# A change to a kernel

A Trainium2 kernel in Tile for eight cores. Each change is traced through the code before it is run; then its result is given, and at the end why.

## The inputs

From the reference program:

~~~python
D_MODEL = 1024
BATCH = 1
SEQ = 256
DEPTH = 2
HEAD_DIM = 64
D_MIX = D_MODEL
RET_HEADS = D_MIX // 4 // HEAD_DIM
RET_W = RET_HEADS * HEAD_DIM
SWA_HEADS = D_MIX // 2 // HEAD_DIM
SWA_KV_HEADS = 2
SWA_GROUP = SWA_HEADS // SWA_KV_HEADS
SWA_W = SWA_HEADS * HEAD_DIM
SWA_KV_W = SWA_KV_HEADS * HEAD_DIM
CONV_CH = D_MIX - RET_W - SWA_W
CONV_GROUPS = 4
CONV_GROUP_DIM = CONV_CH // CONV_GROUPS
CONV_WIDTH = 31
WINDOW = 128
BLOCK = 128
RET_CHUNK = 128
ROPE_THETA = 500000.0
ROPE_DIM = HEAD_DIM // 4
RET_ROPE_THETA = 10000.0
D_FF = 256 * ((8 * D_MODEL // 3 + 255) // 256)
N_EXPERTS = 8
TOP_K = 2
D_FF_EXPERT = 7 * D_MODEL // 2
EPS = 1e-6
NEG_INF = -1e30
N_DENSE = (DEPTH + 1) // 2
N_MOE = DEPTH // 2
D_IN = 4 * RET_W + SWA_W + 2 * SWA_KV_W + 2 * CONV_CH
SPLITS = [RET_W, 2 * RET_W, 3 * RET_W, 4 * RET_W, 4 * RET_W + SWA_W,
          4 * RET_W + SWA_W + SWA_KV_W, 4 * RET_W + SWA_W + 2 * SWA_KV_W]
_drawn_inputs = setup_float32
def setup_float32(seed: int = 0) -> dict:
    key = jax.random.key(0)
    ks = jax.random.split(key, 24)
    f32 = jnp.float32
    def nrm(k, shape, scale):
        return jax.random.normal(k, shape, f32) * scale
    return {
        "x": nrm(ks[0], (BATCH, SEQ, D_MODEL), 1.0),
        "norm_mix_g": 1.0 + nrm(ks[1], (DEPTH, D_MODEL), 0.02),
        "w_in": nrm(ks[2], (DEPTH, D_MODEL, D_IN), D_MODEL ** -0.5),
        "ret_gn_g": 1.0 + nrm(ks[3], (DEPTH, RET_W), 0.02),
        "attn_sinks": nrm(ks[4], (DEPTH, SWA_HEADS), 0.5),
        "conv_dw_w": nrm(ks[5], (DEPTH, CONV_WIDTH, CONV_CH), CONV_WIDTH ** -0.5),
        "conv_dw_b": nrm(ks[6], (DEPTH, CONV_CH), 0.02),
        "conv_ln_g": 1.0 + nrm(ks[7], (DEPTH, CONV_CH), 0.02),
        "conv_ln_b": nrm(ks[8], (DEPTH, CONV_CH), 0.02),
        "conv_pw_w": nrm(ks[9], (DEPTH, CONV_GROUPS, CONV_GROUP_DIM, CONV_GROUP_DIM), CONV_GROUP_DIM ** -0.5),
        "w_out": nrm(ks[10], (DEPTH, D_MIX, D_MODEL), D_MIX ** -0.5),
        "norm_ffn_g": 1.0 + nrm(ks[11], (DEPTH, D_MODEL), 0.02),
        "ffn_w_gate": nrm(ks[12], (N_DENSE, D_MODEL, D_FF), D_MODEL ** -0.5),
        "ffn_w_up": nrm(ks[13], (N_DENSE, D_MODEL, D_FF), D_MODEL ** -0.5),
        "ffn_w_down": nrm(ks[14], (N_DENSE, D_FF, D_MODEL), D_FF ** -0.5),
        "moe_router": nrm(ks[15], (N_MOE, D_MODEL, N_EXPERTS), D_MODEL ** -0.5),
        "moe_w_gate": nrm(ks[16], (N_MOE, N_EXPERTS, D_MODEL, D_FF_EXPERT), D_MODEL ** -0.5),
        "moe_w_up": nrm(ks[17], (N_MOE, N_EXPERTS, D_MODEL, D_FF_EXPERT), D_MODEL ** -0.5),
        "moe_w_down": nrm(ks[18], (N_MOE, N_EXPERTS, D_FF_EXPERT, D_MODEL), D_FF_EXPERT ** -0.5),
        "final_norm_g": 1.0 + nrm(ks[19], (D_MODEL,), 0.02),
    }
def setup_float32(seed=0):
    import zlib
    import numpy as np
    out = dict(_drawn_inputs(seed))
    spreads = {}
    factors = {'ret_gn_g': 13.156,
     'attn_sinks': 8.801,
     'conv_ln_b': 3.444,
     'final_norm_g': 22.808,
     'conv_dw_b': 2.795,
     'conv_ln_g': 4.72,
     'norm_ffn_g': 3.585}
    for name, (base, spread) in spreads.items():
        noise = np.random.default_rng([zlib.crc32(name.encode()), seed]).standard_normal(out[name].shape)
        drawn = base * np.exp(spread * noise) if base else spread * noise
        out[name] = __import__('jax').numpy.asarray(drawn.astype(out[name].dtype))
    for name, factor in factors.items():
        out[name] = (out[name] * factor).astype(out[name].dtype)
    return out
def setup_inputs():
    return {k: jnp.asarray(v).astype(jnp.bfloat16) for k, v in setup_float32(0).items()}
~~~

## The kernel

This version passes the check below.

~~~python
import numpy as np
import concourse.bass as bass
from concourse import mybir
BF = mybir.dt.bfloat16
F32 = mybir.dt.float32
F16 = mybir.dt.float16
ALU = mybir.AluOpType
ACT = mybir.ActivationFunctionType
AX = mybir.AxisListType
CORES = ("core_a", "core_b", "hbm")
GROUPS = [list(range(8))]
WARM = 7
EPS = 1e-6
DH = 64
FFL = 352
FE = 3584
def input_shard_spec():
    return {
        "moe_w_gate": (None, CORES, None, None),
        "moe_w_up": (None, CORES, None, None),
        "moe_w_down": (None, CORES, None, None),
        "ffn_w_gate": (None, None, CORES),
        "ffn_w_up": (None, None, CORES),
        "ffn_w_down": (None, CORES, None),
    }
def _rope(theta, rot, half):
    inv = 1.0 / (theta ** (np.arange(half, dtype=np.float64) / half))
    ang = np.arange(256, dtype=np.float64)[None, :] * inv[:, None]
    c = np.ones((DH, 256))
    s = np.zeros((DH, 256))
    c[:half], c[half:rot] = np.cos(ang), np.cos(ang)
    s[:half], s[half:rot] = -np.sin(ang), np.sin(ang)
    return c, s
def _constants():
    cr, sr = _rope(10000.0, 64, 32)
    cs, ss = _rope(500000.0, 16, 8)
    cos = np.concatenate([cr, cs], 0)
    sin = np.concatenate([sr, ss], 0)
    perm = np.zeros((128, 128))
    for d in range(64):
        perm[(d + 32) % 64, d] = 1.0
        perm[64 + ((d + 8) % 16 if d < 16 else d), 64 + d] = 1.0
    p = np.arange(128)
    decay = np.zeros((4, 128, 256))
    for h in range(4):
        lg = np.log(1.0 - 2.0 ** (-5.0 - h))
        rel = np.arange(256)[None, :] - p[:, None]
        decay[h] = np.where(rel >= 0, np.exp(np.maximum(rel, 0) * lg) / 8, 0.0)
    mask = np.zeros((128, 256))
    mask[:, :128] = np.where(p[None, :] > p[:, None], 0.0, -8e30)
    mask[:, 128:] = np.where(p[None, :] <= p[:, None], 0.0, -8e30)
    upper = (p[:, None] < p[None, :]).astype(np.float64)
    rev = np.zeros((128, 32))
    for s in range(31):
        rev[30 - s, s] = 1.0
    jmask = np.zeros((128, 32))
    seli = np.zeros((128, 32))
    for j in range(4):
        jmask[32 * j:32 * j + 32, j::4] = 0.5
        seli[32 * j:32 * j + 32] = np.eye(32)
    iota = np.broadcast_to(np.arange(128)[None, :], (128, 128))
    bfc = np.concatenate([np.eye(128), perm, mask[:, 128:], mask, upper, rev, jmask, seli, iota, np.ones((128, 128))], 1)
    rot = np.concatenate([cos, perm @ sin], 1)
    decay = np.concatenate([decay, decay[:, :, :128]], 2)
    return bfc.astype(mybir.dt.np(BF)), rot.astype(np.float32), decay.astype(np.float32)
def kernel(tc, ins, outs):
    nc = tc.nc
    out = outs[0]
    bfc_np, rot_np, decay_np = _constants()
    bfc_d = nc.inline_tensor(bfc_np, name="c_bf")
    rot_d = nc.inline_tensor(rot_np, name="c_rot")
    decay_d = nc.inline_tensor(decay_np, name="c_decay")
    eid_d = nc.inline_tensor(np.arange(8, dtype=np.float32).reshape(8, 1), name="c_eid")
    pid = nc.sync.partition_id()
    gid = nc.gpsimd.partition_id()
    par = pid % 2
    head = pid // 2
    kvh = pid // 4
    from contextlib import ExitStack
    es = ExitStack()
    with es:
        const = es.enter_context(tc.sbuf_pool(name="const", bufs=1))
        big = es.enter_context(tc.sbuf_pool(name="big", bufs=1))
        keep = es.enter_context(tc.sbuf_pool(name="keep", bufs=1))
        psum = es.enter_context(tc.psum_pool(name="psum", bufs=8))
        early = ExitStack()
        work = two = early.enter_context(tc.sbuf_pool(name="early", bufs=1))
        def bank(shape, dt=F32, name="bank"):
            return psum.tile(shape, dt, tag="bank", name=name)
        def after(dma, gate):
            tc.add_manual_dep(dma.ins, gate.ins.name, mybir.DependencyInfo(mybir.DependencyClass.Sync, mybir.DependencyReason.DATA), reason="load pacing")
        def order(later, first):
            tc.add_manual_dep(later.ins, first.ins.name, mybir.DependencyInfo(mybir.DependencyClass.NoSync, mybir.DependencyReason.DATA), reason="issue order")
        def chain(*ins_):
            for a, b in zip(ins_, ins_[1:]):
                order(b, a)
        NB = bfc_np.shape[1]
        permf = const.tile([128, 128], F32, name="permf")
        cb = const.tile([128, NB], BF, name="cb")
        rot = const.tile([128, 512], F32, name="rot")
        decay = const.tile([128, 384], F32, name="decay")
        xin = work.tile([128, 2, 1024], BF, name="xin")
        xv = ins["x"][0].rearrange("(n p) d -> p n d", p=128)
        nc.sync.dma_start(out=xin[:, 0, :], in_=xv[:, 0, :])
        nc.scalar.dma_start(out=cb[:, 0:128], in_=bfc_d[:, 0:128])
        nc.sync.dma_start(out=xin[:, 1, :], in_=xv[:, 1, :])
        g8 = const.tile([8, 128], BF, name="g8")
        nc.scalar.dma_start(out=g8[:], in_=ins["norm_mix_g"][0].rearrange("(k p) -> k p", p=128))
        def load_win(l, gate=None):
            w = two.tile([128, 8, 480], BF, name="win", bufs=2)
            src = ins["w_in"][l].rearrange("(k p) c -> p k c", p=128)
            with nc.allow_non_contiguous_dma(reason="column shards"):
                def put(o, n, off):
                    d = nc.sync.dma_start(out=w[:, :, o:o + n], in_=src[:, :, bass.ds(off, n)])
                    if gate is not None:
                        after(d, gate)
                put(416, 32, pid * 32 + 1792)
                put(448, 32, pid * 32 + 2048)
                put(0, 64, head * 64)
                put(64, 64, pid * 64 + 1024)
                put(128, 64, head * 64 + 256)
                put(192, 64, kvh * 64 + 1536)
                put(320, 64, kvh * 64 + 1664)
                put(256, 32, pid * 32 + 512)
                put(288, 32, (pid + 1 - par * 2) * 32 + 512)
                put(384, 32, pid * 32 + 768)
            return w
        win = [load_win(0), None]
        nc.sync.dma_start(out=rot[:], in_=rot_d[:, :])
        nc.sync.dma_start(out=cb[:, 128:NB], in_=bfc_d[:, 128:NB])
        nc.sync.dma_start(out=decay[:], in_=decay_d[bass.ds(head, 1), :, :].rearrange("h p c -> (h p) c"))
        xsh = work.tile([128, 2, 128], BF, name="xsh")
        ident = cb[:, 0:128]
        perm = cb[:, 128:256]
        mask = cb[:, 256:640]
        upper = cb[:, 640:768]
        rev = cb[:, 768:800]
        jmask = cb[:, 800:832]
        seli = cb[:, 832:864]
        iota = cb[:, 864:992]
        ones = cb[:, 992:1120]
        cos, sin = rot[:, 0:256], rot[:, 256:512]
        onesf = const.tile([128, 128], F32, name="onesf")
        nc.vector.memset(onesf[:], 1.0)
        wz = const.tile([128, 256], BF, name="wz")
        nc.vector.memset(wz[:], 0.0)
        wps = bank([128, 256], name="warm")
        for _ in range(16):
            nc.tensor.matmul(wps[:], lhsT=wz[:, 0:128], rhs=wz[:], start=True, stop=True)
        identf = const.tile([128, 128], F32, name="identf")
        nc.vector.tensor_copy(identf[:], ident)
        id16 = const.tile([128, 128], F16, name="id16")
        nc.vector.tensor_copy(id16[:], ident)
        perm16 = const.tile([128, 128], F16, name="perm16")
        perm_i = [nc.vector.tensor_copy(permf[:], perm), nc.vector.tensor_copy(perm16[:], perm)]
        mhalf = const.tile([128, 8], F32, name="mhalf")
        nc.vector.memset(mhalf[:], -0.5)
        def load_small(l, gate=None, pgate=None):
            p = {}
            def ld(eng, **kw):
                d = eng.dma_start(**kw)
                t = gate if eng is nc.sync else pgate
                if t is not None:
                    after(d, t)
            p["wcat"] = two.tile([128, 1024], F16, name="wcat", bufs=2)
            p["wst"] = two.tile([96, 1024], BF, name="wst")
            p["wo_cv"] = two.tile([64, 1024], BF, name="wo_cv", bufs=1)
            p["pw"] = two.tile([32, 64], BF, name="pw", bufs=2)
            p["dww"] = two.tile([31, 32], BF, name="dww", bufs=2)
            p["dwb"] = two.tile([1, 32], BF, name="dwb", bufs=2)
            p["par1"] = two.tile([128, 4], BF, name="par1", bufs=2)
            p["sk"] = two.tile([128, 1], BF, name="sk", bufs=2)
            nc.vector.memset(p["par1"][:], 0.0)
            with nc.allow_non_contiguous_dma(reason="small parameters"):
                g = nc.gpsimd
                ld(g, out=p["dww"][:], in_=ins["conv_dw_w"][l, :, bass.ds(gid * 32, 32)])
                ld(g, out=p["dwb"][:], in_=ins["conv_dw_b"][l:l + 1, bass.ds(gid * 32, 32)])
                ld(g, out=p["sk"][:], in_=ins["attn_sinks"][l:l + 1, bass.ds(gid, 1)].to_broadcast([128, 1]))
                ld(g, out=p["pw"][:], in_=ins["conv_pw_w"][l].rearrange("g c d -> (g c) d")[bass.ds(gid * 32, 32), :])
                ld(g, out=p["par1"][64:96, 0:1], in_=ins["ret_gn_g"][l, bass.ds(gid * 32, 32)].unsqueeze(1))
                ld(g, out=p["par1"][96:128, 1:2], in_=ins["conv_ln_g"][l, bass.ds(gid * 32, 32)].unsqueeze(1))
                ld(g, out=p["par1"][96:128, 2:3], in_=ins["conv_ln_b"][l, bass.ds(gid * 32, 32)].unsqueeze(1))
                ld(nc.sync, out=p["wst"][0:64, :], in_=ins["w_out"][l, bass.ds(pid * 64 + 256, 64), :])
                ld(nc.sync, out=p["wst"][64:96, :], in_=ins["w_out"][l, bass.ds(pid * 32, 32), :])
                ld(nc.sync, out=p["wo_cv"][:], in_=ins["w_out"][l, bass.ds(head * 64 + 768, 64), :])
            return p
        def prep_small(p, gate):
            order_ = []
            dw4 = two.tile([31, 4, 32], BF, name="dw4", bufs=2)
            order_.append(nc.vector.tensor_copy(dw4[:], p["dww"][:].unsqueeze(1).to_broadcast([31, 4, 32])))
            p["par"] = two.tile([128, 4], F32, name="par", bufs=2)
            p["parh"] = two.tile([128, 4], F32, name="parh", bufs=2)
            p["sink"] = two.tile([128, 1], F32, name="sink", bufs=2)
            p["nsink"] = two.tile([128, 1], F32, name="nsink", bufs=2)
            ps = bank([128, 32], name="dwp")
            p["dwp"] = nc.tensor.matmul(ps[:], lhsT=dw4[:].rearrange("p j c -> p (j c)"), rhs=rev[0:31, :], start=True, stop=True)
            w3 = two.tile([128, 32], F32, name="w3", bufs=2)
            nc.vector.tensor_tensor(w3[:], ps[:], jmask, op=ALU.mult)
            wv = two.tile([128, 8], F32, name="wv", bufs=2)
            nc.vector.tensor_reduce(wv[:], w3[:].rearrange("p (q j) -> p q j", j=4), axis=AX.X, op=ALU.add)
            p["dg"] = two.tile([128, 8, 32], F16, name="dg", bufs=2)
            nc.vector.tensor_tensor(p["dg"][:], wv[:].unsqueeze(2).to_broadcast([128, 8, 32]), seli.unsqueeze(1).to_broadcast([128, 8, 32]), op=ALU.mult)
            order_.append(nc.vector.tensor_copy(p["par"][:], p["par1"][:]))
            order_.append(nc.vector.tensor_scalar(p["parh"][:], p["par1"][:], 0.5, None, op0=ALU.mult))
            order_.append(nc.vector.tensor_copy(p["sink"][:], p["sk"][:]))
            order_.append(nc.vector.tensor_scalar(p["nsink"][:], p["sk"][:], -1.0, None, op0=ALU.mult))
            for o in order_:
                order(o, gate)
        def prep_wcat(p):
            nc.gpsimd.tensor_copy(p["wcat"][0:96, :], p["wst"][:])
            pt = bank([64, 32], BF, name="pwt")
            p["pwt"] = nc.tensor.transpose(pt[:], p["pw"][:], ident[0:32, 0:32])
            pwT = two.tile([64, 32], BF, name="pwT", bufs=2)
            nc.vector.tensor_copy(pwT[:], pt[:])
            for hh in range(2):
                pf = bank([128, 512], name="pwf")
                p["pf"] = nc.tensor.matmul(pf[96:128, :], lhsT=pwT[:], rhs=p["wo_cv"][:, hh * 512:(hh + 1) * 512], start=True, stop=True)
                nc.scalar.activation(p["wcat"][96:128, hh * 512:(hh + 1) * 512], pf[96:128, :], ACT.Copy, scale=0.5)
        def gcol(src):
            t = const.tile([128, 1], BF, name="gc%d" % len(gcols))
            tf = const.tile([128, 1], F32, name="gf%d" % len(gcols))
            with nc.allow_non_contiguous_dma(reason="gain column"):
                nc.sync.dma_start(out=t[:], in_=src.unsqueeze(1))
            gcol_i.append(nc.vector.tensor_copy(tf[:], t[:]))
            gcols.append(tf)
            return tf
        gcols = []
        gcol_i = []
        def rstd_chain(ssq):
            ms = keep.tile([128, 2], F32, name="ms")
            nc.vector.tensor_scalar(ms[:], ssq, 1.0 / 1024, EPS, op0=ALU.mult, op1=ALU.add)
            r = keep.tile([128, 2], F32, name="rstd")
            i = nc.gpsimd.tensor_tensor(r[:], ms[:], mhalf[:, 0:2], op=ALU.pow)
            return r, i
        def rstd_bcast(r):
            dg = two.tile([128, 2, 128], F32, name="rdiag")
            for n in range(2):
                i = nc.vector.tensor_scalar(dg[:, n, :], identf[:], r[:, n:n + 1], None, op0=ALU.mult)
            while perm_i:
                order(perm_i.pop(), i)
            ps = bank([128, 256], name="rb")
            nc.tensor.matmul(ps[:], lhsT=onesf[:], rhs=dg[:].rearrange("p n t -> p (n t)"), start=True, stop=True)
            rb = two.tile([128, 256], F32, name="rbs")
            nc.scalar.copy(rb[:], ps[:])
            return ps, rb
        def mixer(l, hT, r, p, lo=None):
            w = win[l]
            parts = [hT] if lo is None else [hT, lo]
            HP = F16 if lo is None else F32
            zc = bank([64, 256], name="zc")
            for k in range(8):
                nc.tensor.matmul(zc[:], lhsT=w[:, k, 416:480], rhs=hT[:, k, :], start=(k == 0), stop=(k == 7))
            zq = [bank([128, 256], name="zq%d" % a) for a in range(2)]
            for a in range(2):
                for k in range(8):
                    nc.tensor.matmul(zq[a][:], lhsT=w[:, k, a * 128:(a + 1) * 128], rhs=hT[:, k, :], start=(k == 0), stop=(lo is None and k == 7))
                if a == 0 and lo is None:
                    rbp, rb = rstd_bcast(r)
            if lo is not None:
                prep_small(p, last)
                for a in range(2):
                    for k in range(8):
                        i = nc.tensor.matmul(zq[a][:], lhsT=w[:, k, a * 128:(a + 1) * 128], rhs=lo[:, k, :], start=False, stop=(k == 7))
                    if a == 0:
                        rbp, rb = rstd_bcast(r)
            zv = [bank([128, 160], name="zv%d" % n) for n in range(2)]
            for n in range(2):
                for i, h in enumerate(parts):
                    for k in range(8):
                        vend = nc.tensor.matmul(zv[n][:], lhsT=h[:, k, n * 128:(n + 1) * 128], rhs=w[:, k, 256:416], start=(i + k == 0), stop=(h is parts[-1] and k == 7))
                        if l == 0 and n + i + k == 0:
                            order(vend, p["dwp"])
                if n == 0:
                    vend0 = vend
                    if l == 0:
                        prep_wcat(p)
            cosr = two.tile([128, 256], F32, name="cosr", tag="cosr")
            sinr = two.tile([128, 256], F32, name="sinr", tag="sinr")
            cga = two.tile([64, 256], F32, name="cga")
            cth = two.tile([32, 256], F32, name="cth")
            hs = two.tile([128, 288], F16, name="hs")
            nc.gpsimd.memset(hs[:, 0:36], 0.0)
            nc.vector.tensor_tensor(cga[:], zc[:], rb[0:64, :], op=ALU.mult)
            nc.scalar.activation(cth[:], cga[32:64, :], ACT.Tanh, scale=0.5)
            nc.vector.scalar_tensor_tensor(hs[0:32, 32:288], cth[:], 1.0, cga[0:32, :], op0=ALU.add, op1=ALU.mult)
            for j in range(1, 4):
                (nc.gpsimd if j == 3 else nc.vector).tensor_copy(hs[32 * j:32 * j + 32, 32 + j:288], hs[0:32, 32:288 - j])
            nc.vector.tensor_tensor(sinr[:], rbp[:], sin, op=ALU.mult)
            nc.vector.tensor_tensor(cosr[:], rbp[:], cos, op=ALU.mult)
            t1 = two.tile([128, 512], HP, name="t1_%d" % l, tag="t1")
            t2 = two.tile([128, 512], HP, name="t2_%d" % l, tag="t2")
            qk = two.tile([128, 512], HP, name="qk_%d" % l, tag="qk")
            for a in range(2):
                c = slice(a * 256, (a + 1) * 256)
                nc.vector.tensor_tensor(t2[:, c], zq[a][:], sinr[:], op=ALU.mult)
                nc.vector.tensor_tensor(t1[:, c], zq[a][:], cosr[:], op=ALU.mult)
                qp = bank([128, 256], name="qp")
                if lo is None:
                    i = nc.tensor.matmul(qp[:], lhsT=perm16[:], rhs=t2[:, c], start=True, stop=False)
                    order(i, vend)
                    nc.tensor.matmul(qp[:], lhsT=id16[:], rhs=t1[:, c], start=False, stop=True)
                    nc.scalar.copy(qk[:, c], qp[:])
                else:
                    i = nc.tensor.matmul(qp[:], lhsT=permf[:], rhs=t2[:, c], start=True, stop=True)
                    order(i, p["pf"] if a else vend0)
                    nc.vector.tensor_tensor(qk[:, c], t1[:, c], qp[:], op=ALU.add)
            cps = bank([128, 2, 32], name="cps")
            for n in range(2):
                nc.tensor.matmul(cps[:, n, :], lhsT=ones[0:1, :], rhs=p["dwb"][:], start=True, stop=False)
                for q in range(8):
                    o = 32 + 128 * n - 4 * q
                    nc.tensor.matmul(cps[:, n, :], lhsT=hs[:, o:o + 128], rhs=p["dg"][:, q, :], start=False, stop=(q == 7))
            cpay = two.tile([128, 12], F32, name="cpay")
            for n in range(2):
                nc.vector.bn_stats(cpay[:, 6 * n:6 * n + 6], cps[:, n, :])
            crec = two.tile([128, 8, 12], F32, name="crec")
            with tc.collective(replica_groups=GROUPS, shared_outs=[crec[:]], sems=1) as cc:
                (rs,) = cc.sems
                inc = cc.remote_dma_broadcast_einops(crec[:], cpay[:], remote_sem=rs, repeat="R p f -> S p R f")
                cc.wait_inc(rs, inc, acquire=[crec[:]])
            ss = bank([128, 384], name="ss")
            order(nc.tensor.matmul(ss[:], lhsT=ident, rhs=mask, start=True, stop=False), vend)
            nc.tensor.matmul(ss[:, 0:128], lhsT=qk[64:128, 0:128], rhs=qk[64:128, 256:384], start=False, stop=False)
            nc.tensor.matmul(ss[:, 128:384], lhsT=qk[64:128, 128:256], rhs=qk[64:128, 256:512], start=False, stop=True)
            st = bank([128, 384], name="st")
            nc.tensor.matmul(st[:, 0:256], lhsT=qk[0:64, 256:384], rhs=qk[0:64, 0:256], start=True, stop=True)
            nc.tensor.matmul(st[:, 256:384], lhsT=qk[0:64, 384:512], rhs=qk[0:64, 128:256], start=True, stop=True)
            vr = two.tile([128, 2, 64], HP, name="vr_%d" % l, tag="vr")
            vs = two.tile([128, 2, 96], F16, name="vs")
            gth = two.tile([128, 2, 32], F32, name="gth")
            for n in range(2):
                nc.scalar.activation(vr[:, n, :], zv[n][:, 0:64], ACT.Copy, scale=r[:, n:n + 1])
                nc.scalar.activation(vs[:, n, :], zv[n][:, 64:160], ACT.Copy, scale=r[:, n:n + 1])
            nc.scalar.activation(gth[:], vs[:, :, 64:96], ACT.Tanh, scale=0.5)
            mx = two.tile([128, 2], F32, name="mx")
            nm = two.tile([128, 2], F32, name="nm")
            rsum = two.tile([128, 2], F32, name="rsum")
            es_ = two.tile([128, 2], F32, name="es")
            pr = two.tile([128, 384], F16, name="pr")
            blk = (slice(0, 128), slice(128, 384))
            for n in range(2):
                nc.vector.tensor_reduce(mx[:, n:n + 1], ss[:, blk[n]], axis=AX.X, op=ALU.max)
            nmi = nc.vector.tensor_scalar(nm[:], mx[:], -0.125, p["nsink"][:], op0=ALU.mult, op1=ALU.min)
            for n in range(2):
                nc.scalar.activation(pr[:, blk[n]], ss[:, blk[n]], ACT.Exp, scale=0.125, bias=nm[:, n:n + 1], accum_out=rsum[:, n:n + 1])
            nc.scalar.activation(es_[:], nm[:], ACT.Exp, bias=p["sink"][:])
            sm = two.tile([128, 384], HP, name="sm_%d" % l, tag="sm")
            order(nc.vector.tensor_tensor(sm[:], st[:], decay[:], op=ALU.mult), nmi)
            ycat = two.tile([128, 256], F16, name="ycat")
            den = two.tile([128, 2], F32, name="den")
            deni = nc.vector.tensor_tensor(den[:], rsum[:], es_[:], op=ALU.add)
            p["den"] = nc.vector.reciprocal(den[:], den[:])
            pn = two.tile([128, 384], F16, name="pn")
            for n in range(2):
                pni = nc.vector.tensor_scalar(pn[:, blk[n]], pr[:, blk[n]], den[:, n:n + 1], None, op0=ALU.mult)
            ro = bank([128, 2, 64], name="ro")
            nc.tensor.matmul(ro[:, 0, :], lhsT=sm[:, 0:128], rhs=vr[:, 0, :], start=True, stop=True)
            nc.tensor.matmul(ro[:, 1, :], lhsT=sm[:, 128:256], rhs=vr[:, 0, :], start=True, stop=False)
            roe = nc.tensor.matmul(ro[:, 1, :], lhsT=sm[:, 256:384], rhs=vr[:, 1, :], start=False, stop=True)
            ptp = bank([128, 384], F16, name="ptp")
            for i in range(3):
                x = nc.tensor.transpose(ptp[:, i * 128:(i + 1) * 128], pn[:, i * 128:(i + 1) * 128], id16[:])
                order(x, roe)
            pT = two.tile([128, 384], F16, name="pT")
            nc.scalar.copy(pT[:], ptp[:])
            ot = bank([64, 256], name="ot")
            nc.tensor.matmul(ot[:], lhsT=vs[:, 0, 0:64], rhs=pT[:, 0:256], start=True, stop=False)
            nc.tensor.matmul(ot[:, 128:256], lhsT=vs[:, 1, 0:64], rhs=pT[:, 256:384], start=False, stop=True)
            nc.scalar.copy(ycat[0:64, :], ot[:])
            bst = two.tile([128, 2, 6], F32, name="bst")
            def norm(stats, name):
                mv = two.tile([128, 2, 2], F32, name=name + "mv")
                for n in range(2):
                    nc.vector.bn_aggr(mv[:, n, :], stats(n))
                ve = two.tile([128, 2], F32, name=name + "ve")
                i = nc.vector.tensor_scalar(ve[:], mv[:, :, 1], EPS, None, op0=ALU.add)
                rs_ = two.tile([128, 2], F32, name=name + "rs")
                nc.gpsimd.tensor_tensor(rs_[:], ve[:], mhalf[:, 0:2], op=ALU.pow)
                return mv, rs_, i
            gs = two.tile([128, 2, 32], F32, name="gs")
            nc.vector.scalar_tensor_tensor(gs[:], gth[:], 1.0, vs[:, :, 64:96], op0=ALU.add, op1=ALU.mult)
            for n in range(2):
                nc.vector.bn_stats(bst[:, n, :], ro[:, n, :])
            mv, rr, reti = norm(lambda n: bst[:, n, :], "ret")
            cmv, crs, first = norm(lambda n: crec[:, :, 6 * n:6 * n + 6], "cv")
            chain(reti, first, deni)
            on = two.tile([128, 2, 32], F32, name="on")
            yr = two.tile([128, 2, 32], F16, name="yr")
            cn = two.tile([128, 2, 32], F16, name="cn")
            for n in range(2):
                oni_ = oni if n else pni
                oni = nc.vector.tensor_scalar(on[:, n, :], ro[:, n, 0:32], mv[:, n, 0:1], rr[:, n:n + 1], op0=ALU.subtract, op1=ALU.mult)
                order(oni, oni_)
            yri = nc.vector.tensor_tensor(yr[:], on[:], gs[:], op=ALU.mult)
            tp2 = bank([128, 256], F16, name="tp2")
            for n in range(2):
                nc.tensor.transpose(tp2[64:96, n * 128:(n + 1) * 128], yr[:, n, :], id16[:])
            for n in range(2):
                cni = nc.vector.tensor_scalar(cn[:, n, :], cps[:, n, :], cmv[:, n, 0:1], crs[:, n:n + 1], op0=ALU.subtract, op1=ALU.mult)
                order(cni, yri)
            tp = bank([128, 256], F16, name="tp")
            for n in range(2):
                nc.tensor.transpose(tp[96:128, n * 128:(n + 1) * 128], cn[:, n, :], id16[:])
            ct = two.tile([128, 256], F32, name="ct", tag="cosr")
            cu = two.tile([128, 256], F32, name="cu", tag="sinr")
            s = slice(96, 128)
            nc.scalar.activation(ct[s, :], tp[s, :], ACT.Tanh, scale=p["parh"][s, 1:2], bias=p["parh"][s, 2:3])
            cui = nc.vector.tensor_scalar(cu[s, :], tp[s, :], p["par"][s, 1:2], p["par"][s, 2:3], op0=ALU.mult, op1=ALU.add)
            order(cui, yri)
            nc.scalar.activation(ycat[64:96, :], tp2[64:96, :], ACT.Copy, scale=p["parh"][64:96, 0:1])
            p["last"] = nc.vector.scalar_tensor_tensor(ycat[s, :], ct[s, :], 1.0, cu[s, :], op0=ALU.add, op1=ALU.mult)
            pay = keep.tile([128, 8, 256], F16, name="pay")
            for i in range(4):
                po = bank([128, 2, 256], name="po")
                for j in range(2):
                    f = 2 * i + j
                    nc.tensor.matmul(po[:, j, :], lhsT=p["wcat"][:, f * 128:(f + 1) * 128], rhs=ycat[:], start=True, stop=True)
                if i % 2:
                    nc.vector.tensor_copy(pay[:, 2 * i:2 * i + 2, :], po[:])
                else:
                    nc.scalar.copy(pay[:, 2 * i:2 * i + 2, :], po[:])
            table(ACT.Silu, pay[:, 6, 0:1])
            return pay
        def table(func, dep):
            t = keep.tile([128, 1], F32, name="tbl")
            nc.scalar.activation(t[0:dep.shape[0], :], dep, func, scale=0.0)
        def warm(rhs, n):
            ps = bank([128, 256], name="warm")
            for _ in range(n):
                i = nc.tensor.matmul(ps[:], lhsT=id16[:], rhs=rhs, start=True, stop=True)
            return i
        def exchange_sum(pay):
            rec = keep.tile([128, 8, 256], F16, name="rec", tag="rec")
            with tc.collective(replica_groups=GROUPS, shared_outs=[rec[:]], sems=1) as cc:
                (rs,) = cc.sems
                inc = cc.remote_dma_broadcast_einops(rec[:], pay[:], remote_sem=rs, rearrange="R p S f -> S p R f")
                cc.wait_inc(rs, inc, acquire=[rec[:]])
            return rec
        def gather(shf, W):
            hf = keep.tile([128, 8, W], F32, name="hT", tag="hT")
            with tc.collective(replica_groups=GROUPS, shared_outs=[hf[:]], sems=1) as cc:
                (rs,) = cc.sems
                inc = cc.remote_dma_broadcast_einops(hf[:], shf[:], remote_sem=rs, repeat="R p f -> S p R f")
                cc.wait_inc(rs, inc, acquire=[hf[:]])
            ssq = keep.tile([128, 2], F32, name="ssqs")
            g1 = nc.vector.tensor_reduce(ssq[:], hf[:, :, 128:130].rearrange("p r f -> p f r"), axis=AX.X, op=ALU.add)
            r, g2 = rstd_chain(ssq[:])
            return hf, r, (g1, g2)
        def reduce_gather(pay, xres, gnext, router=None):
            W = 130 if router is None else 146
            ps = [bank([128, 128], name="sum%d" % n) for n in range(2)]
            for n in range(2):
                nc.tensor.matmul(ps[n][:], lhsT=identf[:], rhs=xres[:, n * 128:(n + 1) * 128], start=True, stop=False)
            i = warm(pay[:, 7, :], WARM)
            load_pieces(1, i)
            rec = exchange_sum(pay)
            sq = keep.tile([128, 256], BF, name="sq")
            shf = keep.tile([128, W], F32, name="sh", tag="sh")
            sh = shf[:].bitcast(F16)
            pq = bank([128, 2], name="ssq")
            if router is not None:
                plg = bank([128, 2, 8], name="plg")
                lo = keep.tile([128, 256], F16, name="shlo")
            for n in range(2):
                c = slice(n * 128, (n + 1) * 128)
                for k in range(8):
                    nc.tensor.matmul(ps[n][:], lhsT=id16[:], rhs=rec[:, k, c], start=False, stop=(k == 7))
            for n in range(2):
                c = slice(n * 128, (n + 1) * 128)
                nc.scalar.activation(sq[:, c], ps[n][:], ACT.Square)
                nc.vector.tensor_scalar(sh[:, c], ps[n][:], gnext[:], None, op0=ALU.mult)
                nc.tensor.matmul(pq[:, n:n + 1], lhsT=sq[:, c], rhs=ones[:, 0:1], start=True, stop=True)
                if router is not None:
                    nc.vector.scalar_tensor_tensor(lo[:, c], ps[n][:], gnext[:], sh[:, c], op0=ALU.mult, op1=ALU.subtract)
                    nc.tensor.matmul(plg[:, n, :], lhsT=sh[:, c], rhs=router, start=True, stop=False)
                    nc.tensor.matmul(plg[:, n, :], lhsT=lo[:, c], rhs=router, start=False, stop=True)
            done = nc.vector.tensor_copy(shf[:, 128:130], pq[:])
            if router is not None:
                done = nc.vector.tensor_copy(shf[:, 130:146], plg[:].rearrange("p n e -> p (n e)"))
            for n in range(2):
                order(nc.vector.tensor_copy(xres[:, n * 128:(n + 1) * 128], ps[n][:]), done)
            behind = warm(sh[:, 0:256], WARM)
            hf, r, gate = gather(shf, W)
            return hf, r, (behind, gate[1])
        gps = bank([128, 8], BF, name="g8t")
        nc.tensor.transpose(gps[:], g8[:], ident[0:8, 0:8])
        gT = const.tile([128, 8], F32, name="gT")
        nc.vector.tensor_copy(gT[:], gps[:])
        hf = keep.tile([128, 8, 130], F32, name="hT", tag="hT")
        hT = hf[:].bitcast(F16)
        ssq0 = keep.tile([128, 2], F32, name="ssqs")
        junk = keep.tile([128, 8, 256], F16, name="rec", tag="rec")
        hlo = work.tile([128, 8, 256], F16, name="hlo", tag="hlo")
        last = None
        tps = [bank([128, 4, 256], BF, name="xt%d" % h) for h in range(2)]
        for n in range(2):
            for k in range(8):
                nc.tensor.transpose(tps[k // 4][:, k % 4, n * 128:(n + 1) * 128], xin[:, n, k * 128:(k + 1) * 128], ident)
        for k in range(8):
            if k % 2:
                hi = nc.scalar.activation(hT[:, k, 0:256], tps[k // 4][:, k % 4, :], ACT.Copy, scale=gT[:, k:k + 1])
            else:
                nc.vector.tensor_scalar(hT[:, k, 0:256], tps[k // 4][:, k % 4, :], gT[:, k:k + 1], None, op0=ALU.mult)
        for n in range(2):
            order(nc.scalar.activation(junk[:, 0:4, :].rearrange("p a b -> p (a b)"), xin[:, n, :], ACT.Square, accum_out=ssq0[:, n:n + 1]), hi)
        r, _ = rstd_chain(ssq0[:])
        for k in range(8):
            last = nc.vector.scalar_tensor_tensor(hlo[:, k, :], tps[k // 4][:, k % 4, :], gT[:, k:k + 1], hT[:, k, 0:256], op0=ALU.mult, op1=ALU.subtract)
        xres = const.tile([128, 256], F32, name="xres")
        wg = big.tile([128, 8, FE], BF, name="wg")
        wu = big.tile([128, 8, FE], BF, name="wu")
        pieces = []
        for cblk in range(8):
            c = slice(cblk * 448, (cblk + 1) * 448)
            for wt, src in ((wg, ins["moe_w_gate"]), (wu, ins["moe_w_up"])):
                for q in range(2):
                    pieces.append((wt[:, 4 * q:4 * q + 4, c], src[0, 0, q * 512:q * 512 + 512, :].rearrange("(k p) f -> p k f", p=128)[:, :, c]))
        def load_pieces(n, gate):
            for _ in range(min(n, len(pieces))):
                o, i = pieces.pop(0)
                after(nc.sync.dma_start(out=o, in_=i), gate)
        p0 = load_small(0)
        nc.sync.dma_start(out=xsh[:], in_=xv[:, :, bass.ds(pid * 128, 128)])
        fg = work.tile([128, 8, FFL], BF, name="fg")
        fu = work.tile([128, 8, FFL], BF, name="fu")
        fd = work.tile([128, 3, 1024], BF, name="fd")
        nc.sync.dma_start(out=fg[:], in_=ins["ffn_w_gate"][0].rearrange("(k p) c -> p k c", p=128))
        nc.sync.dma_start(out=fu[:], in_=ins["ffn_w_up"][0].rearrange("(k p) c -> p k c", p=128))
        nc.sync.dma_start(out=fd[:, 0:2, :], in_=ins["ffn_w_down"][0, 0:256, :].rearrange("(k p) c -> p k c", p=128))
        nc.sync.dma_start(out=fd[0:96, 2, :], in_=ins["ffn_w_down"][0, 256:352, :])
        gffn0 = gcol(ins["norm_ffn_g"][0, bass.ds(pid * 128, 128)])
        gmix1 = gcol(ins["norm_mix_g"][1, bass.ds(pid * 128, 128)])
        gffn1 = gcol(ins["norm_ffn_g"][1, bass.ds(pid * 128, 128)])
        gfb = work.tile([128, 128], BF, name="gfb")
        gfin = const.tile([128, 128], F32, name="gfin")
        nc.sync.dma_start(out=gfb[:], in_=ins["final_norm_g"][bass.ds(pid * 128, 128)].unsqueeze(0).to_broadcast([128, 128]))
        wr_ = const.tile([128, 8], BF, name="router")
        eid = const.tile([128, 1], F32, name="eid")
        nc.sync.dma_start(out=wr_[:], in_=ins["moe_router"][0, bass.ds(pid * 128, 128), :])
        nc.sync.dma_start(out=eid[:], in_=eid_d[bass.ds(pid, 1), :].to_broadcast([128, 1]))
        gcol_i.append(nc.vector.tensor_copy(gfin[:], gfb[:]))
        pay = mixer(0, hT[:, :, 0:256], r, p0, hlo)
        xps = bank([128, 256], BF, name="xres_t")
        for n in range(2):
            nc.tensor.transpose(xps[:, n * 128:(n + 1) * 128], xsh[:, n, :], ident)
        nc.scalar.copy(xres[:], xps[:])
        for i in gcol_i:
            order(i, p0["last"])
        load_pieces(4, p0["den"])
        hf, r, gate = reduce_gather(pay, xres, gffn0)
        hT = hf[:].bitcast(F16)
        win[1] = load_win(1, gate[0])
        p1 = load_small(1, *gate)
        load_pieces(2, gate[0])
        at = work.tile([128, 3, 256], F16, name="at", tag="hlo")
        pos_ = [bank([128, 2, 256], name="po") for i in range(4)]
        rb = None
        for m in range(3):
            mm = 128 if m < 2 else 96
            gu = bank([128, 512], name="gu")
            for a, wt in enumerate((fg, fu)):
                for k in range(8):
                    nc.tensor.matmul(gu[0:mm, a * 256:(a + 1) * 256], lhsT=wt[:, k, m * 128:m * 128 + mm], rhs=hT[:, k, 0:256], start=(k == 0), stop=(k == 7))
            if rb is None:
                _, rb = rstd_bcast(r)
            gr = two.tile([128, 256], F32, name="gr", tag="t1")
            ur = two.tile([128, 256], F32, name="ur", tag="t2")
            sg = two.tile([128, 256], F32, name="sg", tag="qk")
            nc.vector.tensor_tensor(gr[0:mm, :], gu[0:mm, 0:256], rb[0:mm, :], op=ALU.mult)
            nc.scalar.activation(sg[0:mm, :], gr[0:mm, :], ACT.Silu)
            nc.vector.tensor_tensor(ur[0:mm, :], gu[0:mm, 256:512], rb[0:mm, :], op=ALU.mult)
            last = nc.vector.tensor_tensor(at[0:mm, m, :], sg[0:mm, :], ur[0:mm, :], op=ALU.mult)
        for m in range(3):
            mm = 128 if m < 2 else 96
            for f in range(8):
                nc.tensor.matmul(pos_[f // 2][:, f % 2, :], lhsT=fd[0:mm, m, f * 128:(f + 1) * 128], rhs=at[0:mm, m, :], start=(m == 0 and f % 2 == 0), stop=(m == 2 and f % 2 == 1))
        pay = keep.tile([128, 8, 256], F16, name="pay")
        for i in range(4):
            if i % 2:
                nc.vector.tensor_copy(pay[:, 2 * i:2 * i + 2, :], pos_[i][:])
            else:
                nc.scalar.copy(pay[:, 2 * i:2 * i + 2, :], pos_[i][:])
        table(ACT.Exp, at[0:96, 2, 0:1])
        prep_small(p1, last)
        prep_wcat(p1)
        hf, r, gate = reduce_gather(pay, xres, gmix1)
        hT = hf[:].bitcast(F16)
        load_pieces(6, gate[0])
        pay = mixer(1, hT[:, :, 0:256], r, p1)
        load_pieces(4, p1["den"])
        hf, r, gate = reduce_gather(pay, xres, gffn1, wr_[:])
        hT = hf[:].bitcast(F16)
        load_pieces(99, gate[0])
        early.close()
        wdp = work = es.enter_context(tc.sbuf_pool(name="late", bufs=1, reuse_waits="tile"))
        wd = wdp.tile([128, 28, 1024], BF, name="wd")
        for h in range(2):
            for i in range(4):
                after(nc.sync.dma_start(out=wd[:, 7 * i:7 * i + 7, h * 512:(h + 1) * 512], in_=ins["moe_w_down"][0, 0, i * 896:(i + 1) * 896, h * 512:(h + 1) * 512].rearrange("(k p) d -> p k d", p=128)), gate[0])
        lg = work.tile([128, 2, 8], F32, name="lg")
        nc.vector.tensor_reduce(lg[:].rearrange("p n e -> p (n e)"), hf[:, :, 130:146].rearrange("p r f -> p f r"), axis=AX.X, op=ALU.add)
        htok = work.tile([128, 2, 1024], F16, name="htok", tag="htok")
        for n in range(2):
            tps = bank([128, 1024], F16, name="tm")
            for k in range(8):
                tme = nc.tensor.transpose(tps[:, k * 128:(k + 1) * 128], hT[:, k, n * 128:(n + 1) * 128], id16[:])
            hte = nc.scalar.copy(htok[:, n, :], tps[:])
        top = work.tile([128, 2, 8], F32, name="top")
        tix = work.tile([128, 2, 8], mybir.dt.uint32, name="tix")
        for n in range(2):
            nc.vector.max(out=top[:, n, :], in_=lg[:, n, :])
            nc.vector.max_index(tix[:, n, :], top[:, n, :], lg[:, n, :])
        hit = work.tile([128, 2, 2], F32, name="hit")
        nc.vector.tensor_scalar(hit[:], tix[:, :, 0:2], eid[:], None, op0=ALU.is_equal)
        selb = work.tile([128, 2], BF, name="selb")
        nc.vector.tensor_tensor(selb[:], hit[:, :, 0], hit[:, :, 1], op=ALU.add)
        pp = bank([128, 2], name="pos")
        nc.tensor.matmul(pp[:, 0:1], lhsT=upper, rhs=selb[:, 0:1], start=True, stop=True)
        nc.tensor.matmul(pp[:, 1:2], lhsT=ones, rhs=selb[:, 0:1], start=True, stop=False)
        nc.tensor.matmul(pp[:, 1:2], lhsT=upper, rhs=selb[:, 1:2], start=False, stop=True)
        selr = work.tile([128, 2], F32, name="selr")
        nc.vector.tensor_tensor(selr[:], selb[:], r[:], op=ALU.mult)
        pos = work.tile([128, 2], F32, name="pos")
        nc.vector.tensor_copy(pos[:], pp[:])
        dlt = work.tile([128, 2], F32, name="dlt")
        nc.vector.tensor_tensor(dlt[:], top[:, :, 0], top[:, :, 1], op=ALU.subtract)
        nc.vector.tensor_tensor(dlt[:], dlt[:], r[:], op=ALU.mult)
        sg2 = work.tile([128, 2], F32, name="sg2")
        order(nc.scalar.activation(sg2[:], dlt[:], ACT.Tanh, scale=0.5), hte)
        CAP = 128
        acc = keep.tile([128, 8, 256], F16, name="pay")
        oh = work.tile([128, 2, CAP], F16, name="oh")
        ohg = work.tile([128, 2, CAP], F16, name="ohg")
        gate = work.tile([128, 2], F32, name="gate")
        hd = work.tile([128, 2], F32, name="hd")
        xg = work.tile([128, 8, CAP], F16, name="xg", tag="xg")
        ohT = work.tile([128, 256], F16, name="ohT")
        cnt = work.tile([128, 1], mybir.dt.int32, name="cnt")
        pc = bank([128, 1], name="cntp")
        for n in range(2):
            nc.tensor.matmul(pc[:], lhsT=ones, rhs=selb[:, n:n + 1], start=(n == 0), stop=(n == 1))
        def dispatch(src):
            for n in range(2):
                nc.vector.tensor_scalar(oh[:, n, :], iota, pos[:, n:n + 1], selr[:, n:n + 1], op0=ALU.is_equal, op1=ALU.mult)
            for hh in range(2):
                gp = bank([128, 4, CAP], name="gp")
                for k in range(4):
                    kk = hh * 4 + k
                    for n in range(2):
                        nc.tensor.matmul(gp[:, k, :], lhsT=src[:, n, kk * 128:(kk + 1) * 128], rhs=oh[:, n, :], start=(n == 0), stop=(n == 1))
                if hh:
                    nc.scalar.copy(xg[:, 4:8, :], gp[:])
                else:
                    nc.vector.tensor_copy(xg[:, 0:4, :], gp[:])
        def combine_rows():
            for n in range(2):
                nc.vector.tensor_scalar(ohg[:, n, :], iota, pos[:, n:n + 1], gate[:, n:n + 1], op0=ALU.is_equal, op1=ALU.mult)
            tp3 = bank([128, 256], F16, name="ohtp")
            for n in range(2):
                nc.tensor.transpose(tp3[:, n * 128:(n + 1) * 128], ohg[:, n, :], id16[:])
            nc.scalar.copy(ohT[:], tp3[:])
        def expert_up(actT):
            for m in range(28):
                gu = bank([128, 2, CAP], name="gu")
                for a, wt in enumerate((wg, wu)):
                    for k in range(8):
                        nc.tensor.matmul(gu[:, a, :], lhsT=wt[:, k, m * 128:(m + 1) * 128], rhs=xg[:, k, :], start=(k == 0), stop=(k == 7))
                sg = work.tile([128, CAP], F32, name="msg", bufs=3)
                nc.scalar.activation(sg[:], gu[:, 0, :], ACT.Silu)
                nc.vector.tensor_tensor(actT[:, m, :], sg[:], gu[:, 1, :], op=ALU.mult)
        def expert_down(actT, ys, add):
            for h in range(2):
                yp = [bank([128, 256], name="yp%d" % q) for q in range(2)]
                for m in range(28):
                    for q in range(2):
                        o = h * 512 + q * 256
                        nc.tensor.matmul(yp[q][:], lhsT=actT[:, m, :], rhs=wd[:, m, o:o + 256], start=(m == 0), stop=(m == 27))
                nc.scalar.copy(ys[:, h * 512:h * 512 + 256], yp[0][:])
                nc.vector.tensor_copy(ys[:, h * 512 + 256:h * 512 + 512], yp[1][:])
                for i in range(2 * h, 2 * h + 2):
                    po = bank([128, 2, 256], name="po")
                    for j in range(2):
                        f = 2 * i + j
                        nc.tensor.matmul(po[:, j, :], lhsT=ys[:, f * 128:(f + 1) * 128], rhs=ohT[:], start=True, stop=True)
                    o = acc[:, 2 * i:2 * i + 2, :]
                    if add:
                        nc.vector.tensor_tensor(o, po[:], o, op=ALU.add)
                    elif i % 2:
                        nc.vector.tensor_copy(o, po[:])
                    else:
                        nc.scalar.copy(o, po[:])
        dispatch(htok)
        nc.vector.tensor_tensor(hd[:], hit[:, :, 0], hit[:, :, 1], op=ALU.subtract)
        nc.vector.tensor_tensor(hd[:], hd[:], sg2[:], op=ALU.mult)
        nc.vector.tensor_tensor(gate[:], hd[:], selb[:], op=ALU.add)
        nc.vector.tensor_scalar(gate[:], gate[:], 0.5, None, op0=ALU.mult)
        combine_rows()
        nc.vector.tensor_copy(cnt[:], pc[:])
        actT = work.tile([128, 28, CAP], BF, name="actT", tag="htok")
        expert_up(actT)
        ys = work.tile([128, 1024], F16, name="ys", tag="ys")
        n_e = nc.values_load(cnt[0:1, 0:1], min_val=0, max_val=256)
        expert_down(actT, ys, False)
        with tc.If(n_e > CAP, preferred_fallthrough_block=False):
            more = keep.tile([128, 2, 1024], F16, name="more", tag="rec")
            for n in range(2):
                tps = bank([128, 1024], F16, name="tm")
                for k in range(8):
                    nc.tensor.transpose(tps[:, k * 128:(k + 1) * 128], hT[:, k, n * 128:(n + 1) * 128], id16[:])
                nc.scalar.copy(more[:, n, :], tps[:])
            nc.vector.tensor_scalar(pos[:], pos[:], -float(CAP), None, op0=ALU.add)
            dispatch(more)
            combine_rows()
            expert_up(actT)
            expert_down(actT, ys, True)
        fs = [bank([128, 128], name="fs%d" % n) for n in range(2)]
        for n in range(2):
            nc.tensor.matmul(fs[n][:], lhsT=xres[:, n * 128:(n + 1) * 128], rhs=identf[:], start=True, stop=False)
        warm(acc[:, 7, :], WARM)
        rec = exchange_sum(acc)
        shf = keep.tile([128, 130], F32, name="sh", tag="sh")
        sh = shf[:].bitcast(F16)
        sq = keep.tile([128, 256], BF, name="sq")
        for n in range(2):
            for k in range(8):
                nc.tensor.matmul(fs[n][:], lhsT=rec[:, k, n * 128:(n + 1) * 128], rhs=id16[:], start=False, stop=(k == 7))
            nc.scalar.activation(sq[:, 0:128], fs[n][:], ACT.Square, accum_out=shf[:, 128 + n:129 + n])
            nc.vector.tensor_tensor(sh[:, n * 128:(n + 1) * 128], fs[n][:], gfin[:], op=ALU.mult)
        hf, r, _ = gather(shf, 130)
        hv = hf[:].bitcast(F16)
        fin = work.tile([128, 2, 1024], BF, name="fin", tag="htok")
        for n in range(2):
            for h in range(2):
                o = fin[:, n, h * 512:(h + 1) * 512].rearrange("p (r f) -> p r f", r=4)
                i = hv[:, 4 * h:4 * h + 4, n * 128:(n + 1) * 128]
                if h * n:
                    nc.scalar.activation(o, i, ACT.Copy, scale=r[:, n:n + 1])
                else:
                    nc.vector.tensor_scalar(o, i, r[:, n:n + 1], None, op0=ALU.mult)
            (nc.scalar if n else nc.sync).dma_start(out=out[0, n * 128:(n + 1) * 128, :], in_=fin[:, n, :])
~~~

## The check

Each version is built for the chip and then run in the instruction-level simulator with its race detector on. The run must end, and the outputs must be finite and agree with the reference within bounds. A version can fail by a data race, a semaphore race, a deadlock, NaN or inf, wrong values, a read of memory that it has not written, or a refusal by the build. The simulator fills memory that was never written with NaN and refuses most reads of bytes that still belong to an earlier tile. Tile gives a tile its slot at its first write; tiles of one tag take their slots in the order in which the code first writes them, while other ready work may be reordered; a deadlock over slots is found when the kernel is built.

## Change 1, to the kernel above

~~~diff
--- before.py
+++ after.py
@@ -696,6 +696,9 @@
         nc.vector.tensor_scalar(gate[:], gate[:], 0.5, None, op0=ALU.mult)
         combine_rows()
         nc.vector.tensor_copy(cnt[:], pc[:])
+        xhl = [work.tile([128, 256], F16, name="xhi"), keep.tile([128, 256], F16, name="shlo")]
+        nc.vector.tensor_copy(xhl[0][:], xres[:])
+        nc.vector.tensor_tensor(xhl[1][:], xres[:], xhl[0][:], op=ALU.subtract)
         actT = work.tile([128, 28, CAP], BF, name="actT", tag="htok")
         expert_up(actT)
         ys = work.tile([128, 1024], F16, name="ys", tag="ys")
@@ -713,11 +716,11 @@
             combine_rows()
             expert_up(actT)
             expert_down(actT, ys, True)
+        rec = exchange_sum(acc)
         fs = [bank([128, 128], name="fs%d" % n) for n in range(2)]
         for n in range(2):
-            nc.tensor.matmul(fs[n][:], lhsT=xres[:, n * 128:(n + 1) * 128], rhs=identf[:], start=True, stop=False)
-        warm(acc[:, 7, :], WARM)
-        rec = exchange_sum(acc)
+            for t in range(2):
+                nc.tensor.matmul(fs[n][:], lhsT=xhl[t][:, n * 128:(n + 1) * 128], rhs=id16[:], start=(t == 0), stop=False)
         shf = keep.tile([128, 130], F32, name="sh", tag="sh")
         sh = shf[:].bitcast(F16)
         sq = keep.tile([128, 256], BF, name="sq")
~~~

### Trace

1. The diff, hunk by hunk.
- Hunk 1 adds tile `xhi` in the `late` pool (`work`) and a second `keep` tile named `shlo`, each [128, 256] F16. It also adds one VectorE copy and one VectorE subtract from `xres`.
- Hunk 2 moves `exchange_sum(acc)` ahead of the `fs` banks and removes `warm(acc[:, 7, :], WARM)`. Each fp32 seed matmul becomes two fp16 ones against `id16`.

2. Does `xhi` still fit? The total is close, so it is added in bytes per partition, padded to 32.
- `const`: permf 512, cb 2240, rot 2048, decay 1536, g8 256, onesf/wz/identf 1536, id16/perm16 512, mhalf 32, gain columns 192, gT 32, xres 1024, gfin 512, router and eid 64. Sum 10496.
- `big`: 2 × 8 × 3584 × 2 = 114688.
- `keep`: hT at W=146 4672, pay 4096, rec 4096, sh 608, sq 512, shlo 512, and ms, rstd, ssqs, tbl 128. Sum 14624.
- `late`: wd 57344, htok/actT/fin 7168, xg 2048, ys 2048, msg 1536, oh/ohg/ohT 1536, lg/top/tix 192, nine small tiles (hit, selb, selr, pos, dlt, sg2, gate, hd, cnt) 288. Sum 72160, and 72672 with `xhi`.
- The total is 10496 + 114688 + 14624 + 72672 = 212480. The Trainium skill (SBUF) gives 224 KiB less 16 KiB of DMA scratch, about 208 KiB = 212992. With `late` open it fits with a few hundred bytes left; before the change there were 512 more. A small reserve not printed could matter, so some risk remains.

3. Does the second `shlo` overwrite something live? The first is `lo` in `reduce_gather`, written only with `router`. Its last reader is `nc.tensor.matmul(plg[:, n, :], lhsT=lo[:, c], ...)`. The result reaches `shf[:, 130:146]`, is gathered, and becomes `lg`, long before `gate`. Both tiles are 512 bytes, and Tile makes the new first write wait for that reader's release. No later call passes a router, so the new tile is not displaced. This closes without a slot cycle.

4. Who writes the bytes of `xhi`, and do old bytes interfere? `tensor_copy(xhl[0][:], xres[:])` writes all 256 columns first, then the subtract reads them. The pool has `reuse_waits="tile"`, so the write waits for the `early` tiles underneath, whose uses all precede `early.close()`. `xres` was last written in the third `reduce_gather`, by `nc.vector.tensor_copy(xres[:, n * 128:(n + 1) * 128], ps[n][:])`, for n=0 and 1. All 256 columns exist, and nothing writes them afterwards.

5. Are the operands legal? VectorE reads fp32 and F16 from SBUF, both starting at partition 0, and writes F16 to SBUF. That avoids the different-quadrant hang. The subtract is elementwise, not an accumulation. Same-engine read-after-write on `xhl[0]` needs a wait, which Tile generates. The matmuls take two F16 SBUF operands, [128,128] each, into fp32 PSUM.

6. Does the seed have the same value? For n=0, t=0: `lhsT=xhi[:, 0:128]` with `id16` gives the transposed high part; t=1 adds the low part. n=1 uses columns 128:256. High plus low loses about 2^-22 relative, or the small F16 subnormal step for tiny values, far below bf16 output rounding. The residual stream is nowhere near the F16 maximum; `pay` already carries its summands in F16. The orientation [token, feature] matches the old `rhs=identf` form.

7. Are the PSUM flags right? In each of the two banks: t=0 `start=True`, t=1 `start=False`, then eight `rec` matmuls with `start=False`, stop at k=7. `start` clears the bits of that bank only; `fs0` and `fs1` are separate bank tiles. The group has ten matmuls in order on TensorE, and no other group enters the bank.

8. Does moving the exchange open a race or a cycle? `acc` is written in `expert_down`, before and inside the `If`; the send reads it after. `rec` shares its slot with `more`, whose readers are in the `If`; the collective is still issued after that block, with `wait_inc(rs, inc, acquire=[rec[:]])` ahead of readers. The seeds do not read `rec`, and the collective does not need `fs`. No circular wait appears.

9. Did `warm` carry any wait? Its bank result is read by nobody, and the returned instruction was discarded here. Removing it frees one bank use and changes timing only. `fs0` and `fs1` then take two of eight slots after the last `po` banks release.

10. The `If` boundary: `xhl` is written on VectorE before it and read on TensorE after it. Neither branch writes either tile, so the values survive both paths, and Tile adds the cross-engine wait.

11. No fault was found. The riskiest new access is the write to the reused `shlo` slot, closed by the `plg` matmul being its predecessor's last reader. The remaining doubt is the space margin of a few hundred bytes. The forecast is a pass.

Verdict before the run: it passes the check (chance of passing: 85 in 100).

### Result

The version passed the check.

## Why change 1 passed

A near version deadlocked:

~~~text
concourse.bass_interp.DeadlockException: Deadlock detected!
Tile tm_1988 (needed by I-1986, BassTileConditionalBlock from kernel.py::707) is waiting for a slot of tag 'bank' of pool 'psum' (bufs=8); only 2 of that tag's slots are held (by fs0_1846, fs1_1847), but this control-flow block can't start until as many are free as its body uses.
If the tiles on a line above must be live at the same time, raise bufs= for their tag or give some of them another tag.
Core 0, ins I-2734, InstRemoteDMABroadcastHostgenTriggerAnt from kernel.py::434 deadlocked waiting for instruction I-1997, InstTensorCopy from kernel.py::713 to start in instruction I-2734
[cut]
~~~

From that version to this one:

~~~diff
--- before.py
+++ after.py
@@ -697,11 +697,11 @@
         combine_rows()
         nc.vector.tensor_copy(cnt[:], pc[:])
+        xhl = [work.tile([128, 256], F16, name="xhi"), keep.tile([128, 256], F16, name="shlo")]
+        nc.vector.tensor_copy(xhl[0][:], xres[:])
+        nc.vector.tensor_tensor(xhl[1][:], xres[:], xhl[0][:], op=ALU.subtract)
         actT = work.tile([128, 28, CAP], BF, name="actT", tag="htok")
         expert_up(actT)
         ys = work.tile([128, 1024], F16, name="ys", tag="ys")
         n_e = nc.values_load(cnt[0:1, 0:1], min_val=0, max_val=256)
-        fs = [bank([128, 128], name="fs%d" % n) for n in range(2)]
-        for n in range(2):
-            nc.tensor.matmul(fs[n][:], lhsT=xres[:, n * 128:(n + 1) * 128], rhs=identf[:], start=True, stop=False)
         expert_down(actT, ys, False)
         with tc.If(n_e > CAP, preferred_fallthrough_block=False):
@@ -718,4 +718,8 @@
             expert_down(actT, ys, True)
         rec = exchange_sum(acc)
+        fs = [bank([128, 128], name="fs%d" % n) for n in range(2)]
+        for n in range(2):
+            for t in range(2):
+                nc.tensor.matmul(fs[n][:], lhsT=xhl[t][:, n * 128:(n + 1) * 128], rhs=id16[:], start=(t == 0), stop=False)
         shf = keep.tile([128, 130], F32, name="sh", tag="sh")
         sh = shf[:].bitcast(F16)
~~~

The riskiest point is the lifetime of the two `fs` banks against the `If`. Its body allocates tag `bank` repeatedly (`tm`, `gp`, `ohtp`, `gu`, `yp`, `po`), and the message states the deciding rule: the block "can't start until as many are free as its body uses".

In the near version the seed matmuls, `lhsT=xres[...]` with `start=True`, stood before `expert_down(actT, ys, False)`. `fs0` and `fs1` therefore took slots before the `If`. Their last readers, the `ACT.Square` and the multiply by `gfin[:]`, follow the `rec` matmuls, which need the exchange of `acc`, which the `If` may rewrite. The block waited for banks that only code after it could release. The message names exactly these holders, `fs0_1846` and `fs1_1847`.

This version first writes the banks after the block: `rec = exchange_sum(acc)`, then `fs = [bank(...)...]` and the seeds. No `fs` bank is held when the block starts. The starting kernel also created `fs` after the block.

What crosses the block is `xhl`, in SBUF under other tags, so it takes none of these slots. The values hold too: `xhi` plus `shlo` restores `xres` closely, only t=0 starts each bank, and `id16` as moving operand keeps the [token, feature] orientation.

On a chip. No chip run of this version is shown, and a pass in the simulator leaves that open.

The trace in hindsight. Steps 8 and 9 decided it: no circular wait, and `fs` taking banks after the block. They never state the block's own demand for free slots, so the strongest reason is only half given.

Step 2's items recount to 10496, 114688, 14624 and 72672, sum 212480, leaving a few hundred bytes of the about 208 KiB; the pass settles that the build accepts it. Its doubt about an unprinted reserve was a guess.

Step 8's "The seeds do not read `rec`, and the collective does not need `fs`" holds. Step 10 is right that `xhl` is written before the block and read after it. Steps 3 to 7 also hold against the code.

To carry over. When PSUM tiles are moved around a Tile `If` whose body uses the same tag, check whether a tile first written before the block is released only after it; those slots count against what the block needs to start.
